# A change to a kernel

A Trainium2 kernel in Tile. Each change is traced through the code before it is run; then its result is given, and at the end why.

## The inputs

From the reference program:

~~~python
D_MODEL = 2048
BATCH = 1
SEQ = 256
DEPTH = 1
LRU_WIDTH = D_MODEL
LRU_HEADS = 16
LRU_HEAD_DIM = LRU_WIDTH // LRU_HEADS
CONV_W = 4
LRU_C = 8.0
HEAD_DIM = 128
N_Q_HEADS = 16
N_KV_HEADS = 4
GQA_GROUP = N_Q_HEADS // N_KV_HEADS
WINDOW = 128
ATTN_WIDTH = N_Q_HEADS * HEAD_DIM
KV_WIDTH = N_KV_HEADS * HEAD_DIM
N_BRANCHES = 2
C_IN = 2 * LRU_WIDTH + ATTN_WIDTH + 2 * KV_WIDTH + N_BRANCHES * D_MODEL
SPLITS = tuple(np.cumsum([LRU_WIDTH, LRU_WIDTH, ATTN_WIDTH, KV_WIDTH, KV_WIDTH]).tolist())
FFN_HIDDEN = int(math.ceil(8 * D_MODEL / 3 / 256) * 256)
N_MOD = 6
EPS = 1e-6
kernel_name = "hybrid_rglru_swa_sink_adaln_block"
_drawn_inputs = setup_inputs
def setup_inputs(seed: int = 0) -> dict:
    key = jax.random.key(seed)
    ks = jax.random.split(key, 24)
    f32 = jnp.float32
    def nrm(k, shape, scale):
        return jax.random.normal(k, shape, f32) * scale
    a0 = jax.random.uniform(ks[11], (DEPTH, LRU_WIDTH), f32, 0.9, 0.999)
    p0 = a0 ** (1.0 / LRU_C)
    lru_lambda = jnp.log(p0) - jnp.log1p(-p0)
    return {
        "x": nrm(ks[0], (BATCH, SEQ, D_MODEL), 1.0),
        "c": nrm(ks[1], (BATCH, D_MODEL), 1.0),
        "ada_w": nrm(ks[2], (DEPTH, D_MODEL, N_MOD * D_MODEL), D_MODEL ** -0.5),
        "ada_b": nrm(ks[3], (DEPTH, N_MOD * D_MODEL), 0.01),
        "norm1_g": 1.0 + nrm(ks[4], (DEPTH, D_MODEL), 0.02),
        "w_in": nrm(ks[5], (DEPTH, D_MODEL, C_IN), D_MODEL ** -0.5),
        "b_in": nrm(ks[6], (DEPTH, C_IN), 0.01),
        "conv_w": nrm(ks[7], (DEPTH, CONV_W, LRU_WIDTH), CONV_W ** -0.5),
        "conv_b": nrm(ks[8], (DEPTH, LRU_WIDTH), 0.01),
        "lru_wa": nrm(ks[9], (DEPTH, LRU_HEADS, LRU_HEAD_DIM, LRU_HEAD_DIM), LRU_HEAD_DIM ** -0.5),
        "lru_ba": nrm(ks[10], (DEPTH, LRU_WIDTH), 0.01),
        "lru_wx": nrm(ks[12], (DEPTH, LRU_HEADS, LRU_HEAD_DIM, LRU_HEAD_DIM), LRU_HEAD_DIM ** -0.5),
        "lru_bx": nrm(ks[13], (DEPTH, LRU_WIDTH), 0.01),
        "lru_lambda": lru_lambda,
        "sinks": nrm(ks[14], (DEPTH, N_Q_HEADS), 0.5),
        "w_lru_out": nrm(ks[15], (DEPTH, LRU_WIDTH, D_MODEL), LRU_WIDTH ** -0.5),
        "w_attn_out": nrm(ks[16], (DEPTH, ATTN_WIDTH, D_MODEL), ATTN_WIDTH ** -0.5),
        "w_o": nrm(ks[17], (DEPTH, D_MODEL, D_MODEL), D_MODEL ** -0.5),
        "norm2_g": 1.0 + nrm(ks[18], (DEPTH, D_MODEL), 0.02),
        "w_ffn_in": nrm(ks[19], (DEPTH, D_MODEL, 2 * FFN_HIDDEN), D_MODEL ** -0.5),
        "w_ffn_out": nrm(ks[20], (DEPTH, FFN_HIDDEN, D_MODEL), FFN_HIDDEN ** -0.5),
        "final_g": 1.0 + nrm(ks[21], (D_MODEL,), 0.02),
    }
def setup_inputs(seed=0):
    import zlib
    import numpy as np
    out = dict(_drawn_inputs(seed))
    spreads = {}
    factors = {'ada_b': 2.782,
     'norm1_g': 4.259,
     'b_in': 4.816,
     'conv_b': 5.821,
     'lru_ba': 40.35,
     'lru_bx': 27.97,
     'sinks': 7.97,
     'norm2_g': 4.583,
     'final_g': 7.701}
    for name, (base, spread) in spreads.items():
        noise = np.random.default_rng([zlib.crc32(name.encode()), seed]).standard_normal(out[name].shape)
        drawn = base * np.exp(spread * noise) if base else spread * noise
        out[name] = __import__('jax').numpy.asarray(drawn.astype(out[name].dtype))
    for name, factor in factors.items():
        out[name] = (out[name] * factor).astype(out[name].dtype)
    return out
~~~

## The kernel

This version passes the check below. Parts that the changes do not touch are left out, as marked.

~~~python
import math
from contextlib import ExitStack
import concourse.bass as bass
import concourse.tile as tile
from concourse import mybir
from concourse.masks import make_identity
from concourse._compat import with_exitstack
F32 = mybir.dt.float32
F32R = mybir.dt.float32r
AF = mybir.ActivationFunctionType
ALU = mybir.AluOpType
AX = mybir.AxisListType
PSUM = bass.MemoryType.PSUM
P = 128
D = 2048
S = 256
NK = D // P
HID = 5632
NH = HID // P
EPS = 1e-6
NEG = -1.0e30
QK = 128 ** -0.5
CH = 1024
V_C, V_N1, V_N2 = 0, 16, 32
V_BIN = 48
V_CW = V_BIN + 88
V_CB = V_CW + 64
V_BA, V_BX, V_LAM = V_CB + 16, V_CB + 32, V_CB + 48
V_ADA = V_CB + 64
V_SINK = V_ADA + 96
NV = V_SINK + 16
SL_U, SL_LG, SL_Q, SL_K, SL_V, SL_GL, SL_GA = 0, 4, 8, 12, 13, 14, 18
ADA_T = (0, 1, 2, 3, 4)
AHEAD, N_HI, N_LO, N_ADA, N_B4 = 6, 4, 3, 2, 25
N_K = 1
N_WARM = (6, 15, 5)
N_PIECES, N_F, K_FIRST = 3, 4, 2
H_0 = 2.0
H_US = 0.07
AHEAD_T = 2.5
SLACK = (2.0, 2.0)
LATE = 1.0
T_START = (31.0, 33.0)
N_SPARE = 5
T_PE, T_DVE, T_ACT, T_DMA = 2.62 / 1024, 1.13 / 1024, 0.95 / 1024, 1.46 / 1024
@with_exitstack
def hybrid_layer(
    ctx: ExitStack, tc, vecs, x_t, ada_k, ada_t, ada_g, w_in, bv_row, bm_row, bg_row, lru_w, w_lru, w_att, w_o,
    w_f1, w_f2a, w_f2b, w_f2c, fg_row, out,
):
    nc = tc.nc
    ctx.enter_context(tc.manual_schedule())
    const = ctx.enter_context(tc.tile_pool(name="const", bufs=1))
    wp = ctx.enter_context(tc.tile_pool(name="wp", bufs=1))
    hp = ctx.enter_context(tc.tile_pool(name="hp", bufs=1))
    bp = ctx.enter_context(tc.tile_pool(name="bp", bufs=N_B4))
    ap_ = ctx.enter_context(tc.tile_pool(name="ap", bufs=1))
    sp = ctx.enter_context(tc.tile_pool(name="sp", bufs=2))
    ps_w = ctx.enter_context(tc.tile_pool(name="ps_w", bufs=4, space=PSUM))
    ps_m = ctx.enter_context(tc.tile_pool(name="ps_m", bufs=4, space=PSUM))
    dp = ctx.enter_context(tc.tile_pool(name="dp", bufs=1, space=bass.MemoryType.DRAM))
    used = {"b4": 0, "m": 0}
    room = {"b4": N_B4 - 1, "m": 4}
    def free(b4=0, m=0):
        used["b4"] -= b4
        used["m"] -= m
    def b4(name, dt=F32, shape=(4, S)):
        used["b4"] += 1
        return bp.tile([P, *shape], dt, tag="b4", name=name)
    def wtile(name):
        return ps_w.tile([P, 2, S], F32, tag="w", name=name)
    def mtile(name):
        used["m"] += 1
        return ps_m.tile([P, 512], F32, tag="m", name=name)
    def f32(ap):
        return ap.bitcast(F32)
    def rows(t):
        return slice(t * P, (t + 1) * P)
    def early_root():
        nc.scalar.activation(sp.tile([P, 1], F32, tag="st", name="early"), eps_t, AF.Sqrt)
    vec = const.tile([P, NV], F32, name="vec")
    nc.sync.dma_start(vec, vecs)
    def load_x(name):
        ts = []
        for q in range(4):
            t = b4(f"{name}{q}")
            nc.sync.dma_start(t, x_t[:, 4 * q:4 * q + 4, :])
            ts.append(t)
        return ts
    xT = load_x("xT")
    first = [b4(f"ak{i}", F32, (NK // 2, P)) for i in range(2)]
    for i in range(2):
        nc.sync.dma_start(first[i], ada_k[i])
    ones = const.tile([P, P], F32, name="ones")
    nc.vector.memset(ones, 1.0)
    eps_t = const.tile([P, 1], F32, name="eps_t")
    nc.vector.memset(eps_t, EPS)
    ident = const.tile([P, P], F32, name="ident")
    make_identity(nc, ident)
    def keep_warm(n):
        warm = mtile("warm")
        for _ in range(n):
            nc.tensor.matmul(warm[:, 0:P], lhsT=ones, rhs=ones, start=True, stop=True)
        free(m=1)
    keep_warm(N_WARM[0])
    cact = const.tile([P, NK], F32, name="cact")
    nc.scalar.activation(cact, vec[:, V_C:V_C + NK], AF.Silu)
    early_root()
    crow = ap_.tile([P, D], F32, tag="pal", name="crow")
    c_ps = []
    for i in range(4):
        cs = slice(i * 512, (i + 1) * 512)
        nc.vector.tensor_tensor(
            crow[:, cs].rearrange("p (j n) -> p j n", n=P), ident.unsqueeze(1).broadcast_to([P, 4, P]),
            cact[:, 4 * i:4 * i + 4].unsqueeze(2).broadcast_to([P, 4, P]), op=ALU.mult,
        )
        c_ps.append(mtile(f"c_ps{i}"))
        nc.tensor.matmul(c_ps[i], lhsT=ones, rhs=crow[:, cs], start=True, stop=True)
    sqx = [b4(f"sqx{q}") for q in range(4)]
    def squares(q):
        for h in ((slice(0, 4),) if q < 3 else (slice(0, 2), slice(2, 4))):
            nc.scalar.activation(sqx[q][:, h, :], xT[q][:, h, :], AF.Square)
        a = sqx[q]
        for n in (2, 1):
            nc.vector.tensor_tensor(a[:, 0:n, :], a[:, 0:n, :], a[:, n:2 * n, :], op=ALU.add)
        if q in (1, 2):
            nc.vector.tensor_tensor(a[:, 0, :], a[:, 0, :], sqx[q - 1][:, 0, :], op=ALU.add)
    def c_rows(a, b):
        for i in range(a, b):
            nc.vector.tensor_copy(crow[:, i * 512:(i + 1) * 512], c_ps[i])
            free(m=1)
    keep_warm(N_WARM[1])
    c_rows(0, 1)
    squares(0)
# ... lines 135 to 138 left out
    squares(3)
    sc_ps = wtile("sc_ps")[:, 0, 0:P]
    def sum_first(a, b):
        for k in range(a, b):
            nc.tensor.matmul(
                sc_ps, lhsT=cact[:, k:k + 1].broadcast_to([P, P]), rhs=first[k // 8][:, k % 8, :],
                start=k == 0, stop=k == NK - 1,
            )
    clock = {"pe": 0.0, "dve": 0.0, "act": 0.0, "dma": 0.0, "slack": SLACK[0]}
    def charge(dve=0.0, act=0.0):
        clock["dve"] = max(clock["dve"], clock["pe"]) + dve
        clock["act"] = max(clock["act"], clock["pe"]) + act
    def load_time(cols):
        clock["dma"] = max(clock["dma"], clock["pe"]) + cols * T_DMA
        return clock["dma"] + 2
# ... lines 154 to 156 left out
    def run_posts():
        for g in list(posts):
            try:
                charge(*next(g))
            except StopIteration:
                posts.remove(g)
    class Side:
        def __init__(self, gen, most=1):
            self.gen, self.most = gen, most
            self.cost = next(gen)
        def fits(self):
            c = self.cost
            return all(n == 0 or used[k] + n <= room[k] for k, n in zip(("b4", "m"), c[2:4])) and (len(c) < 5 or c[4]())
        def advance(self, force=False):
            if self.cost is None or not (force or self.fits()):
                return False
            charge(*self.cost[:2])
            self.cost = next(self.gen, None)
            return True
        def finish_to(self, there):
            while not there():
                assert self.advance(True)
        def finish(self, meanwhile):
            while self.cost is not None:
                if not self.advance():
                    clock["pe"] += 1
                    meanwhile()
    def run_sides(end):
        for s in sides:
            for _ in range(s.most):
                if s.cost is None:
                    break
                if max(clock["dve"], clock["pe"]) + s.cost[0] > end + clock["slack"]:
                    if s.fits():
                        return
                    break
                if max(clock["act"], clock["pe"]) + s.cost[1] > end + clock["slack"] or not s.advance():
                    break
    items = []
    live = {}
    at = {"load": 0, "hi": 0, "lo": 0}
    def do_load(i):
        src, cols = items[i][0], items[i][1]
        raw = wp.tile([P, CH], F32, tag="raw", name=f"raw{i}", bufs=AHEAD - 1)
        nc.sync.dma_start(raw[:, :cols], src)
        live[i] = [raw, None, None, load_time(cols)]
    def do_hi(i):
        cols, keep = items[i][1], items[i][4]
        if keep:
            hi = b4(f"hi{i}", F32R, (CH,))
        else:
            hi = wp.tile([P, CH], F32R, tag="hi", name=f"hi{i}", bufs=N_HI)
        nc.scalar.copy(hi[:, :cols], live[i][0][:, :cols])
        clock["act"] = max(clock["act"], live[i][3])
        charge(0, cols * T_ACT)
        live[i][1], live[i][3] = hi, clock["act"]
    def do_lo(i):
        cols, keep = items[i][1], items[i][4]
        if keep:
            lo = b4(f"lo{i}", F32R, (CH,))
        else:
            lo = wp.tile([P, CH], F32R, tag="lo", name=f"lo{i}", bufs=N_LO)
        raw, hi = live[i][0], live[i][1]
        nc.vector.tensor_tensor(lo[:, :cols], raw[:, :cols], f32(hi[:, :cols]), op=ALU.subtract)
        clock["dve"] = max(clock["dve"], live[i][3])
        charge(cols * T_DVE, 0)
        live[i][2], live[i][3] = lo, clock["dve"]
        live[i][0] = None
    def upto(what, fn, n):
        while at[what] < min(n, len(items)):
            fn(at[what])
            at[what] += 1
    def step(i):
# ... lines 230 to 242 left out
        if post is not None:
            posts.append(post())
    def in_rows_of(bank):
        return bank.rearrange("p j n -> p (j n)")
    def mm3(ps, l, r, start, stop):
        (lh, ll), (rh, rl) = l, r
        nc.tensor.matmul(ps, lhsT=lh, rhs=rh, start=start, stop=False, skip_group_check=True)
        nc.tensor.matmul(ps, lhsT=lh, rhs=rl, start=False, stop=False, skip_group_check=True)
        nc.tensor.matmul(ps, lhsT=ll, rhs=rh, start=False, stop=stop, skip_group_check=True)
    def add_slab(slab, name, act, k0, k1, post, in_rows=False, before=None, late=0):
        banks = []
        def products(a, b):
            def go(hi, lo):
                if a == k0 + late and before is not None:
                    before()
                if a == k0:
                    banks.extend(wtile(f"{name}_{k0}_{i}") for i in range(2))
                parts = [(kt, f) for kt in range(a, b) for f in range(2 if in_rows else 4)]
                if b == k1:
                    parts.sort(key=lambda p: p[1])
                for kt, f in parts:
                    first, last = kt == k0, kt == k1 - 1
                    ah, al = act(kt)
                    c0 = (kt - a) * 512
                    if in_rows:
                        w = (hi[:, c0:c0 + 512], lo[:, c0:c0 + 512])
                        mm3(banks[f].rearrange("p j n -> p (j n)"), (ah[:, rows(f)], al[:, rows(f)]), w, first, last)
                    else:
                        cs = slice(c0 + f * P, c0 + (f + 1) * P)
                        mm3(banks[f // 2][:, f % 2, :], (hi[:, cs], lo[:, cs]), (ah, al), first and f % 2 == 0, last)
            return go
        for a in range(k0, k1, 2):
            b = min(a + 2, k1)
            items.append((
                slab[:, a * 512:b * 512], (b - a) * 512, products(a, b), (lambda: post(banks)) if b == k1 else None,
                False, 1,
            ))
    modc = const.tile([P, 6, NK], F32, name="modc")
    class Halves:
        def __init__(self, srcs):
            self.srcs, self.got, self.n, self.own = srcs, [], 0, 0
            self.spare, self.limit, self.ahead = lambda: False, len(srcs), AHEAD_T
        def fetch(self):
            while self.n < min(len(self.srcs), self.limit) and clock["dma"] < clock["pe"] + self.ahead:
                if self.own < N_ADA:
                    t = wp.tile([P, CH], F32, tag="araw", name=f"aw{self.n}", bufs=N_ADA)
# ... lines 289 to 298 left out
        def here(self):
            return bool(self.got) and self.got[0][2] < clock["pe"] + LATE
        def take(self):
            t, kind, _ = self.got.pop(0)
            if kind == "own":
                self.own -= 1
            else:
                free(b4=1)
            return t
    cols_done = set()
# ... lines 309 to 329 left out
    h_both = hp.tile([P, NK, 2, S], F32R, tag="h", name="h_both")
    h_hi, h_lo = h_both[:, :, 0, :], h_both[:, :, 1, :]
    def hact(kt):
        while kt not in h_done:
            if not hmod.advance() and not ada.advance():
                clock["pe"] += 1
                halves.fetch()
        return h_hi[:, kt, :], h_lo[:, kt, :]
    normed = set()
    h_done = set()
    def x_norm(kt, n):
        x = xT[kt // 4][:, kt % 4:kt % 4 + n, :]
        nc.vector.tensor_tensor(x, x, rx.unsqueeze(1).broadcast_to([P, n, S]), op=ALU.mult)
        normed.update(range(kt, kt + n))
    hx = {}
    def h_f32(kt):
        tj = hx[kt] = sp.tile([P, S], F32, tag="t2", name=f"hx{kt}")
        nc.scalar.activation(
            tj, xT[kt // 4][:, kt % 4, :], AF.Identity, bias=modc[:, 0, kt:kt + 1], scale=modc[:, 1, kt:kt + 1],
        )
    def h_low(kt):
        nc.vector.tensor_tensor(h_lo[:, kt, :], hx[kt], f32(h_hi[:, kt, :]), op=ALU.subtract)
        h_done.add(kt)
    def modulated():
        for kt in range(2):
# ... lines 355 to 363 left out
        for kt in range(2, NK):
# ... lines 365 to 373 left out
        free(b4=4)
        make_mask()
    START = [s + g for g in range(4) for s in (SL_U, SL_LG)] + [SL_K, SL_V] + list(range(SL_Q, SL_Q + 4))
    ready = set()
    acc, ga = {}, {}
    def start_post(i, s):
        def post(banks):
            if i == 0:
                acc[s] = b4(f"acc{s}")
            a = acc[s]
            if i > 0:
                for b in range(2):
                    a2 = a[:, 2 * b:2 * b + 2, :]
                    nc.vector.tensor_tensor(a2, banks[b], a2, op=ALU.add)
                yield 1.2, 0
            elif s == SL_V:
                for b in range(2):
                    nc.vector.tensor_tensor(
                        a[:, 2 * b:2 * b + 2, :], banks[b], bvb[0].rearrange("p (j n) -> p j n", n=S), op=ALU.add
                    )
                yield 1.2, 0
            else:
                for f in range(4):
                    v = V_BIN + 4 * s + f
                    nc.scalar.activation(a[:, f, :], banks[f // 2][:, f % 2, :], AF.Identity, bias=vec[:, v:v + 1])
                yield 0, 1.6
            if i == 0 and s == SL_V:
                free(b4=1)
            if i == N_PIECES - 1:
                ready.add(s)
        return post
    def piece_ready(i):
        def before():
            if i == N_PIECES - 1:
                sides[:0] = mix
                halves.spare = lambda: False
                clock["slack"] = SLACK[1]
        return before
    bvb = []
    def load_bias():
        bvb.append(b4("bvb", F32, (512,)))
        nc.sync.dma_start(bvb[0], bv_row.partition_broadcast(P))
    class First:
        def __init__(self, slabs):
            self.slabs, self.w, self.banks = slabs, {}, []
        def load(self, kt):
            for n, s in enumerate(self.slabs):
                if n % 2 == 0:
                    t = b4(f"wf{kt}{n}", F32, (2, 512))
                self.w[kt, n] = t[:, n % 2, :]
                nc.sync.dma_start(t[:, n % 2, :], w_in[s][:, kt * 512:(kt + 1) * 512])
# ... lines 425 to 437 left out
        def post(self, n):
            for _ in start_post(0, self.slabs[n])(self.banks[n]):
                pass
            if n > 1:
                free(m=2)
# ... lines 443 to 465 left out
    def ada_rows():
# ... lines 467 to 471 left out
        pa = ap_.tile([P, D], F32, tag="pal", name="pa")
        nc.gpsimd.memset(pa, 0.0)
        nc.sync.dma_start(pa[0:1, :], bg_row)
        for kt in range(NK):
# ... lines 476 to 491 left out
    nsp = const.tile([P, NK], F32, name="nsp")
    psp = const.tile([P, NK], F32, name="psp")
    def decay(_):
        lam = vec[:, V_LAM:V_LAM + NK]
        e_ = sp.tile([P, NK], F32, tag="sm", name="e_")
        z_ = sp.tile([P, NK], F32, tag="sm2", name="z_")
        w_ = sp.tile([P, NK], F32, tag="sm3", name="w_")
# ... lines 499 to 502 left out
        nc.scalar.activation(z_, z_, AF.Exp, scale=-1.0)
# ... lines 504 to 522 left out
    def lru(g):
# ... lines 524 to 541 left out
        waiting = []
        def sigmoids():
            for ps, dst, i, vb in waiting:
                for j in range(2):
                    h = 4 * g + 2 * i + j
                    nc.scalar.activation(dst[:, 2 * i + j, :], ps[:, j, :], AF.Sigmoid, bias=vec[:, vb + h:vb + h + 1])
            waiting.clear()
            free(m=2)
        for i in range(2):
# ... lines 551 to 553 left out
            for w, dst, vb in ((0, r, V_BA), (1, ig, V_BX)):
                ps = mtile(f"lr{g}{w}{i}").rearrange("p (j n) -> p j n", n=S)
                for j in range(2):
# ... lines 557 to 559 left out
                    )
                waiting.append((ps, dst, i, vb))
        free(b4=1)
        yield 0, 1.4
# ... lines 564 to 586 left out
        free(b4=5)
# ... lines 588 to 593 left out
        free(b4=1)
        y_hi[g], y_lo[g] = yh, yl
    masks = []
    def make_mask():
        mask = sp.tile([P, 256], F32, tag="rx", name="mask", bufs=1)
        masks.append(mask)
        nc.vector.memset(mask, 0.0)
        nc.gpsimd.affine_select(
            out=mask[:, 0:P], in_=mask[:, 0:P], compare_op=ALU.is_gt, fill=NEG, base=0,
            pattern=[[1, P]], channel_multiplier=-1,
        )
        nc.gpsimd.affine_select(
            out=mask[:, P:256], in_=mask[:, P:256], compare_op=ALU.is_ge, fill=NEG, base=0,
            pattern=[[-1, P]], channel_multiplier=1,
        )
    at_hi, at_lo = {}, {}
    def attention(g):
# ... lines 611 to 615 left out
        for blk in range(2):
# ... lines 617 to 639 left out
            mx = sp.tile([P, 4], F32, tag="mx", name=f"mx{g}{blk}")
            nm = sp.tile([P, 4], F32, tag="nm", name=f"nm{g}{blk}")
            den = sp.tile([P, 4], F32, tag="den", name=f"den{g}{blk}")
            es = sp.tile([P, 4], F32, tag="es", name=f"es{g}{blk}")
# ... lines 644 to 650 left out
            for j in range(4):
                nc.scalar.activation(sc[:, j, :], sc[:, j, :], AF.Exp, bias=nm[:, j:j + 1], accum_out=den[:, j:j + 1])
            yield 0.8 + 0.3 * blk, 0
            nc.vector.tensor_tensor(den, den, es, op=ALU.add)
            nc.vector.reciprocal(den, den)
            for j in range(4):
                nc.vector.tensor_scalar(sc[:, j, :], sc[:, j, :], den[:, j:j + 1], None, op0=ALU.mult)
            yield 0, 0, 0, blk + 1
            pts, pTs = [], []
            for kb in range(blk + 1):
                pt = mtile(f"pt{g}{blk}{kb}")
                for j in range(4):
                    nc.tensor.transpose(pt[:, j * P:(j + 1) * P], sc[:, j, kb * P:(kb + 1) * P], ident)
                pts.append(pt)
            yield 0, 0.55 * (blk + 1)
            for kb in range(blk + 1):
                pT = sp.tile([P, 512], F32, tag="t2", name=f"pT{g}{blk}{kb}")
                nc.scalar.copy(pT, pts[kb])
                pTs.append(pT)
            free(m=blk + 1)
            yield 0, 0, 0, 1
            po = mtile(f"o{g}{blk}")
            for kb in range(blk + 1):
                nc.tensor.matmul(po, lhsT=vt[:, kb, g * P:(g + 1) * P], rhs=pTs[kb], start=kb == 0, stop=kb == blk)
            pov = po.rearrange("p (j n) -> p j n", n=P)
            dst = slice(blk * P, (blk + 1) * P)
            yield 0, 0.55
            nc.scalar.copy(oh[:, :, dst], pov)
            yield 0.6, 0
            nc.vector.tensor_tensor(ol[:, :, dst], pov, f32(oh[:, :, dst]), op=ALU.subtract)
            free(m=1)
        free(b4=2)
        at_hi[g], at_lo[g] = oh, ol
    def mixers(todo):
        for f, g in todo:
            yield from f(g)
    gl, m_hi, m_lo = {}, {}, {}
    bias = {}
    def load_gate_bias(s):
        def before():
            bias[s] = sp.tile([P, 512], F32, tag="bm", name=f"bm{s}", bufs=1)
            nc.sync.dma_start(bias[s], bm_row[(s - SL_GL) * 512:(s - SL_GL + 1) * 512].partition_broadcast(P))
        return before
    def gate_post(s, i, to):
        def post(banks):
            dst, b = b4(f"gate{s}", F32, (2, 512)), bias.pop(s)
            for t in range(2):
                nc.vector.tensor_tensor(dst[:, t, :], in_rows_of(banks[t]), b, op=ALU.add)
            yield 1.4, 0
            nc.scalar.activation(dst, dst, AF.Sigmoid)
            to[i] = dst
            yield 0, 1.1
        return post
    def gated(banks, g):
        for t in range(2):
            nc.vector.tensor_tensor(g[:, t, :], in_rows_of(banks[t]), g[:, t, :], op=ALU.mult)
    def lru_post(s):
        def post(banks):
            if s == 3:
                free(b4=8)
                halves.spare = lambda: len(halves.got) - halves.own < N_SPARE and (
                    len(at_lo) == 4 or used["b4"] + 4 <= room["b4"]
                )
            gated(banks, gl[s])
            yield 1.4, 0
        return post
    def turned(rows_, name):
        pts = [mtile(f"{name}{i}").rearrange("p (j n) -> p j n", n=S) for i in range(2)]
        for j in range(4):
            for t in range(2):
                nc.tensor.transpose(pts[j // 2][:, j % 2, rows(t)], rows_[:, t, j * P:(j + 1) * P], ident)
        return pts
    def parts_of(pts, hi, lo):
        for i in range(2):
            nc.scalar.copy(hi[:, 2 * i:2 * i + 2, :], pts[i])
        yield 0, 1.2
        for i in range(2):
            nc.vector.tensor_tensor(lo[:, 2 * i:2 * i + 2, :], pts[i], f32(hi[:, 2 * i:2 * i + 2, :]), op=ALU.subtract)
        free(m=2)
        yield 1.4, 0
    def att_post(s):
        def post(banks):
            gated(banks, ga[s])
            yield 1.4, 0
            nc.vector.tensor_tensor(ga[s], ga[s], gl[s], op=ALU.add)
            yield 1.13, 0
            yield 0, 0
            pts = turned(ga[s], f"mt{s}")
            yield 0, 0
            mh, ml = b4(f"mh{s}", F32R), b4(f"ml{s}", F32R)
            yield from parts_of(pts, mh, ml)
            m_hi[s], m_lo[s] = mh, ml
            free(b4=2)
        return post
    def force(g):
        return any([m.advance() for m in mix])
    def of(his, los, until=None):
        def act(kt):
            g = kt // 4
            while until is not None and g not in los:
                assert until(g), (used, [x.cost for x in mix])
            while until is None and g not in los:
                run_posts()
            return his[kt // 4][:, kt % 4, :], los[kt // 4][:, kt % 4, :]
        return act
    for i in range(4):
        add_slab(w_in[SL_GL + i], f"wgl{i}", hact, 0, NK, gate_post(SL_GL + i, i, gl), True, load_gate_bias(SL_GL + i), 4)
    yact = of(y_hi, y_lo, lambda g: force(g))
    aact = of(at_hi, at_lo, lambda g: force(g))
    for s in range(4):
        add_slab(w_lru[s], f"wl{s}", yact, 0, NK, lru_post(s), True)
    for i in range(4):
        add_slab(w_in[SL_GA + i], f"wga{i}", hact, 0, NK, gate_post(SL_GA + i, i, ga), True, load_gate_bias(SL_GA + i), 4)
    for s in range(4):
        add_slab(w_att[s], f"wa{s}", aact, 0, NK, att_post(s), True)
    x1d = dp.tile([S, D], F32, name="x1d")
    x1T, second = [], {}
    def o_post(s):
        def post(banks):
            if s == 0:
                x1T.extend(load_x("x1T"))
                second["fs"] = b4("fs2")
            if s == 3:
                second_norm(banks)
                return
            if s == 2:
                early_root()
            yield 0, 0
            for f in range(4):
                xf = x1T[s][:, f, :]
                nc.vector.scalar_tensor_tensor(
                    xf, banks[f // 2][:, f % 2, :], modc[:, 2, 4 * s + f:4 * s + f + 1], xf,
                    op0=ALU.mult, op1=ALU.add,
                )
            yield 1.3, 0
            sq = b4(f"sq{s}")
            nc.scalar.activation(sq, x1T[s], AF.Square)
            yield 0, 0.95
            nc.vector.tensor_reduce(second["fs"][:, s, :], sq.rearrange("p k s -> p s k"), axis=AX.X, op=ALU.add)
            yield 1.14, 0
        return post
    mact = of(m_hi, m_lo)
    def x_first():
        ada.finish(halves.fetch)
    for s in range(4):
        add_slab(w_o[s], f"wo{s}", mact, 0, NK, o_post(s), before=x_first if s == 3 else None)
    pts = {}
    def rows_of(i, of_w=False):
        s, t = divmod(i, 2)
        pt = wtile(f"ptx{i}").rearrange("p j n -> p (j n)") if of_w else mtile(f"ptx{i}")
        for j in range(4):
            nc.tensor.transpose(pt[:, j * P:(j + 1) * P], x1T[s][:, j, rows(t)], ident)
        pts[i] = (pt, 0 if of_w else 1)
    def rows_out(i):
        s, t = divmod(i, 2)
        pt, m = pts.pop(i)
        xr = b4(f"xr{i}", F32, (512,))
        nc.scalar.copy(xr, pt)
        nc.sync.dma_start(x1d[rows(t), s * 512:(s + 1) * 512], xr)
        free(b4=1, m=m)
    h2 = {}
    def second_norm(banks):
        sides[:] = [ada_ffn]
        fs = second["fs"]
        both = h2["both"] = hp.tile([P, NK, 2, S], F32R, tag="h", name="h2_both")
        hh, hl = both[:, :, 0, :], both[:, :, 1, :]
        ps = mtile("r2_ps")[:, 0:S]
        for s in range(3):
            nc.tensor.matmul(ps, lhsT=ones, rhs=fs[:, s, :], start=s == 0, stop=False, skip_group_check=True)
        sq = b4("sq3")
        for f in range(4):
            xf = x1T[3][:, f, :]
            nc.vector.scalar_tensor_tensor(
                xf, banks[f // 2][:, f % 2, :], modc[:, 2, 12 + f:13 + f], xf, op0=ALU.mult, op1=ALU.add
            )
            nc.scalar.activation(sq[:, f, :], xf, AF.Square)
        for f in range(4):
            nc.tensor.matmul(ps, lhsT=ones, rhs=sq[:, f, :], start=False, stop=f == 3, skip_group_check=True)
        r2 = b4("r2")[:, 0, :]
        nc.scalar.activation(r2, ps, AF.Sqrt, bias=eps_t, scale=1.0 / D)
        nc.vector.reciprocal(r2, r2)
        free(m=1)
        for i in range(6):
            rows_of(i, i in (3, 4))
        for i in range(4):
            rows_out(i)
            if i < 2:
                rows_of(6 + i)
        def scaled(p):
            for kt in (2 * p, 2 * p + 1):
                xk = x1T[kt // 4][:, kt % 4, :]
                nc.vector.scalar_tensor_tensor(xk, xk, modc[:, 4, kt:kt + 1], r2, op0=ALU.mult, op1=ALU.mult)
        def high(p):
            for kt in (2 * p, 2 * p + 1):
                nc.scalar.activation(
                    hh[:, kt, :], x1T[kt // 4][:, kt % 4, :], AF.Identity, bias=modc[:, 3, kt:kt + 1]
                )
        def low(p):
            for kt in (2 * p, 2 * p + 1):
                nc.vector.scalar_tensor_tensor(
                    hl[:, kt, :], x1T[kt // 4][:, kt % 4, :], modc[:, 3, kt:kt + 1], f32(hh[:, kt, :]),
                    op0=ALU.add, op1=ALU.subtract,
                )
        def rest():
            for p in range(NK // 2):
                if 0 < p < 4:
                    rows_out(4 + p)
                for stage, ahead in ((low, 2), (scaled, 3), (high, 3)):
                    if p + ahead < NK // 2:
                        stage(p + ahead)
                yield 1.33, 1.4
        scaled(0)
        high(0)
        rows_out(4)
        low(0)
        scaled(1)
        high(1)
        low(1)
        scaled(2)
        high(2)
        charge(3.5, 1.6)
        posts.append(rest())
    f_hi, f_lo, silu = {}, {}, {}
    def h2act(kt):
        return h2["both"][:, kt, 0, :], h2["both"][:, kt, 1, :]
    def gate_f_post(s):
        def post(banks):
            sg = silu[s] = b4(f"sg{s}", F32, (2, 512))
            for t in range(2):
                nc.scalar.activation(sg[:, t, :], in_rows_of(banks[t]), AF.Silu)
            yield 0, 1.3
        return post
    def up_f_post(s):
        def post(banks):
            sg = silu.pop(s)
            for t in range(2):
                nc.vector.tensor_tensor(sg[:, t, :], in_rows_of(banks[t]), sg[:, t, :], op=ALU.mult)
            yield 1.4, 0
            yield 0, 0
            pts = turned(sg, f"ft{s}_")
            yield 0, 0
            fh, fl = b4(f"fh{s}", F32R), b4(f"fl{s}", F32R)
            yield from parts_of(pts, fh, fl)
            f_hi[s], f_lo[s] = fh, fl
        return post
    for s in range(11):
        add_slab(w_f1[s], f"fg{s}", h2act, 0, NK, gate_f_post(s), True)
        add_slab(w_f1[11 + s], f"fu{s}", h2act, 0, NK, up_f_post(s), True)
    fact = of(f_hi, f_lo)
    fin = {}
    def last_first():
        ada_ffn.finish(streams[-1].fetch)
        last = hp.tile([P, 4, D], F32, tag="h", name="last")
        fin["x2"], fin["fg"] = last[:, 0:2, :], last[:, 2, :]
        fin["ss"] = const.tile([P, 2, 5], F32, name="ss3")
        for n in range(3):
            for t in range(2):
                pool, tag = ((ps_w, "w"), (ps_m, "m"))[n // 2]
                fin[t, n] = pool.tile([P, 512], F32, tag=tag, name=f"pf{t}{n}")
    def fetch_last():
        yield 0, 0
        nc.sync.dma_start(fin["fg"], fg_row.partition_broadcast(P))
        for t in range(2):
            yield 0, 0
            nc.sync.dma_start(fin["x2"][:, t, :], x1d[rows(t), :])
    N_HOLD = 4
    EARLY = NH - 2 * N_HOLD
    def out_products(jobs, t2=(0, 1), hold=None, after=None):
        def go(hi, lo):
            if hold is not None:
                hold.extend((hi, lo, j) for j in jobs)
            if jobs[0][0] == 0 and jobs[0][1] == 0:
                last_first()
                sides.append(Side(fetch_last()))
            for t in t2:
                for kt in sorted({j[0] for j in jobs}):
                    ah, al = fact(kt)
                    mine = [j for j in jobs if j[0] == kt]
                    for k, (l, w) in enumerate(((ah, hi), (ah, lo), (al, hi))):
                        for _, n, c0 in mine:
                            if (t, n) not in fin:
                                fin[t, n] = mtile(f"pl{t}")
                            nc.tensor.matmul(
                                fin[t, n], lhsT=l[:, rows(t)], rhs=w[:, c0:c0 + 512], start=kt == 0 and k == 0,
                                stop=kt == (EARLY if (t, n) == (1, 3) else NH) - 1 and k == 2,
                            )
            if after is not None:
                after()
        return go
    def add_block(t, ps, c0, cols, dst=None):
        x2 = fin["x2"][:, t, c0:c0 + cols]
        y = sp.tile([P, 512], F32, tag="t2", name=f"y{t}_{c0}")[:, :cols]
        nc.vector.tensor_tensor(y, ps, bcs[5][:, c0:c0 + cols], op=ALU.mult)
        dst = x2 if dst is None else dst
        nc.vector.tensor_tensor(dst, y, x2, op=ALU.add)
        return y, dst
    def residual(t, n):
        y, x2 = add_block(t, fin[t, n], n * 512, 512)
        yield
        nc.scalar.activation(y, x2, AF.Square, accum_out=fin["ss"][:, t, n:n + 1])
    def first_blocks():
        for n in range(3):
            for t in range(2):
                g = residual(t, n)
                next(g)
                yield 1.2, 0
                next(g, None)
                yield 0, 0.7
        for t in range(2):
            x2 = fin["x2"][:, t, :3 * 512]
            nc.vector.tensor_tensor(x2, x2, fin["fg"][:, :3 * 512], op=ALU.mult)
            yield 1.7, 0
    for kt in range(0, NH, 2):
        for i in range(2):
            items.append((w_f2a[kt + i], CH, out_products([(kt + i, 0, 0), (kt + i, 1, 512)]), None, False, 1))
        items.append((
            w_f2b[kt // 2], CH, out_products([(kt, 2, 0), (kt + 1, 2, 512)]),
            first_blocks if kt == NH - 2 else None, False, 1,
        ))
    held = []
    def root(t, ss, bias):
        r = sp.tile([P, 1], F32, tag="r3", name=f"r3{t}")
        nc.scalar.activation(r, ss, AF.Sqrt, bias=bias, scale=1.0 / D)
        return r
    def finish_first():
        for _ in residual(0, 3):
            pass
        st = sp.tile([P, 1], F32, tag="st", name="st30")
        nc.vector.tensor_reduce(st, fin["ss"][:, 0, 0:4], axis=AX.X, op=ALU.add)
        r = root(0, st, eps_t)
        nc.vector.reciprocal(r, r)
        x2, fg, o = fin["x2"][:, 0, :], fin["fg"], out[rows(0), :]
# ... lines 983 to 987 left out
    def early_rows():
        add_block(1, fin[1, 3], 3 * 512, 512)
        early_root()
        yield 1.2, 0
    def last_rows():
        for i in range(2):
            ps = fin["late", i] = wtile(f"late{i}")[:, 0, :]
            for n, (hi, lo, (kt, _, c0)) in enumerate(held):
                mm3(
                    ps, [a[:, rows(1)] for a in fact(kt)], [w[:, c0 + i * 256:c0 + (i + 1) * 256] for w in (hi, lo)],
                    n == 0, n == len(held) - 1,
                )
    def finish_last():
# ... lines 1001 to 1006 left out
        nc.scalar.activation(y, z, AF.Square, accum_out=ss[:, 4:5])
        pre = sp.tile([P, 1], F32, tag="st", name="st31")
# ... lines 1009 to 1024 left out
    for kt in range(0, NH, 2):
# ... lines 1026 to 1039 left out
    halves = Halves([
        ada_t[ADA_T.index(m), kt, :, j * CH:(j + 1) * CH] for group in cols for j in range(2) for m, kt in group
    ])
    ada = Side(ada_cols(cols, halves), 3)
    hmod = Side(modulated(), 2)
    def fetch_to(n):
        halves.spare, halves.limit, halves.ahead = lambda: halves.n < n, n, 1e9
        halves.fetch()
    fetch_to(2)
# ... lines 1049 to 1051 left out
    sum_first(0, NK // 2)
    ssc = mtile("ssc")
    for t in range(2):
        for q in (2, 3):
            nc.tensor.matmul(
                ssc[:, t:t + 1], lhsT=sqx[q][:, 0, rows(t)], rhs=ones[:, 0:1], start=q == 2, stop=q == 3,
                skip_group_check=True,
            )
    rc = sp.tile([P, 2], F32, tag="rc", name="rc")
    nc.scalar.activation(rc, ssc[:, 0:2], AF.Sqrt, bias=eps_t, scale=1.0 / D)
    free(m=1)
    sum_first(NK // 2, NK)
    def until(cols):
        while not cols <= cols_done:
            ada.advance(True)
    ada.advance(True)
    ada.advance(True)
    nc.vector.reciprocal(rc, rc)
    diag = sqx[0][:, 2, :]
    nc.vector.tensor_scalar(diag[:, rows(0)], ident, rc[:, 0:1], None, op0=ALU.mult)
    nc.scalar.activation(diag[:, rows(1)], ident, AF.Copy, scale=rc[:, 1:2])
    rx_ps = mtile("rx_ps")[:, 0:S]
    nc.tensor.matmul(rx_ps, lhsT=ones, rhs=diag, start=True, stop=True)
    keep_warm(N_WARM[2])
    rx = sp.tile([P, S], F32, tag="rx", name="rx", bufs=1)
    nc.scalar.copy(rx, rx_ps)
    dst = modc[:, 1, 0:1]
    nc.vector.tensor_tensor_reduce(
        out=sqx[0][:, 1, 0:P], in0=sc_ps, in1=ident, op0=ALU.mult, op1=ALU.add, scale=1.0,
        scalar=vec[:, V_ADA + NK:V_ADA + NK + 1], accum_out=dst,
    )
    nc.vector.scalar_tensor_tensor(dst, dst, 1.0, vec[:, V_N1:V_N1 + 1], op0=ALU.add, op1=ALU.mult)
    cols_done.add((1, 0))
    until({(0, 0)})
    x0 = xT[0][:, 0, :]
    nc.vector.scalar_tensor_tensor(x0, x0, dst, rx_ps, op0=ALU.mult, op1=ALU.mult)
    hx[0] = sp.tile([P, S], F32, tag="t2", name="hx0")
    nc.vector.tensor_scalar(hx[0], x0, modc[:, 0, 0:1], None, op0=ALU.add)
    normed.update((0, 1))
    free(b4=6, m=1)
    for n in range(N_F):
        begin.products(0, n)
    for _ in range(3):
        hmod.advance(True)
    upto("load", do_load, 2)
    until({(0, 1), (1, 1)})
    hmod.advance(True)
    fetch_to(10)
    for n in range(N_F):
# ... lines 1101 to 1104 left out
    upto("lo", do_lo, 1)
    hmod.advance(True)
    for n in range(2):
        begin.post(n)
# ... lines 1109 to 1118 left out
    halves.spare = lambda: len(halves.got) - halves.own < N_SPARE
    halves.limit, halves.ahead = len(halves.srcs), AHEAD_T
    streams.append(halves)
    sides.extend((hmod, ada, ada_ffn))
    for i in range(len(items)):
        step(i)
    finish_first()
    finish_last()
def _layout(i):
    import numpy as np
    f = lambda n: np.asarray(i[n])
    col = lambda v: v.reshape(-1, P).T
    def slabs(w):
        n = w.shape[1] // 512
        return w.reshape(NK, P, n, 512).transpose(2, 1, 0, 3).reshape(n, P, NK * 512)
    def pairs(w):
        return w.reshape(NH // 2, 2, P, 512).transpose(0, 2, 1, 3).reshape(NH // 2, P, CH)
    ada_w, ada_b = f("ada_w")[0], f("ada_b")[0]
    vecs = np.concatenate(
        [col(f("c")[0]), col(f("norm1_g")[0]), col(f("norm2_g")[0]), col(f("b_in")[0])]
        + [col(f("conv_w")[0, k]) for k in range(4)]
        + [col(f("conv_b")[0]), col(f("lru_ba")[0]), col(f("lru_bx")[0]), col(f("lru_lambda")[0]), col(ada_b)]
        + [np.broadcast_to(f("sinks")[0], (P, 16))],
        axis=1,
    )
    a_t = np.stack([ada_w[:, m * D:(m + 1) * D].T.reshape(NK, P, D) for m in ADA_T])
    lru = np.stack([f("lru_wa")[0], f("lru_wx")[0]]).reshape(2, 4, 4, P, P).transpose(1, 3, 0, 2, 4)
    w2 = f("w_ffn_out")[0]
    a_k = ada_w[:, D:D + P].reshape(2, NK // 2, P, P).transpose(0, 2, 1, 3)
    made = {
        "vecs": vecs, "x_t": f("x")[0].T.reshape(NK, P, S).transpose(1, 0, 2), "ada_k": a_k,
        "ada_t": a_t, "ada_g": ada_w[:, 5 * D:].reshape(NK, P, D),
        "w_in": slabs(f("w_in")[0]), "bv_row": f("b_in")[0, 6656:7168], "bm_row": f("b_in")[0, 7168:], "bg_row": ada_b[None, 5 * D:], "lru_w": lru,
        "w_lru": slabs(f("w_lru_out")[0]), "w_att": slabs(f("w_attn_out")[0]), "w_o": slabs(f("w_o")[0]),
        "w_f1": slabs(f("w_ffn_in")[0]), "w_f2a": w2[:, :CH].reshape(NH, P, CH),
        "w_f2b": pairs(w2[:, CH:CH + 512]), "w_f2c": pairs(w2[:, CH + 512:]),
        "fg_row": f("final_g"),
    }
    return {k: np.ascontiguousarray(v) for k, v in made.items()}
def kernel(**inputs):
    import concourse.bacc as _bacc
    from concourse.bass_utils import run_bass_kernel_spmd as _run
    nc = _bacc.Bacc("TRN2", target_bir_lowering=False, num_devices=1)
    arrays, args = {}, []
    for name, a in _layout(inputs).items():
        arrays[f"in_{name}_dram"] = a
        args.append(
            nc.dram_tensor(f"in_{name}_dram", a.shape, mybir.dt.from_np(a.dtype), kind="ExternalInput").ap()
        )
    args.append(nc.dram_tensor("out_dram", (S, D), F32, kind="ExternalOutput").ap())
    with tile.TileContext(nc) as tc:
        hybrid_layer(tc, *args)
    r = _run(nc, [arrays], core_ids=[0])
    return r.results[0]["out_dram"].reshape(1, S, D)
~~~

## The check

Each version is built for the chip and then run in the instruction-level simulator with its race detector on. The run must end, and the outputs must be finite and agree with the reference within bounds. A version can fail by a data race, a semaphore race, a deadlock, NaN or inf, wrong values, a read of memory that it has not written, or a refusal by the build. The simulator fills memory that was never written with NaN and refuses most reads of bytes that still belong to an earlier tile. Tile gives a tile its slot at its first write; tiles of one tag take their slots in the order in which the code first writes them, while other ready work may be reordered; a deadlock over slots is found when the kernel is built.

## Change 1, to the kernel above

~~~diff
--- before.py
+++ after.py
@@ -34,6 +34,7 @@
 AHEAD, N_HI, N_LO, N_ADA, N_B4 = 6, 4, 3, 2, 25
 N_K = 1
 N_WARM = (6, 15, 5)
+N_WARM_2 = (2, 5)
 N_PIECES, N_F, K_FIRST = 3, 4, 2
 H_0 = 2.0
 H_US = 0.07
@@ -45,7 +46,7 @@
 T_PE, T_DVE, T_ACT, T_DMA = 2.62 / 1024, 1.13 / 1024, 0.95 / 1024, 1.46 / 1024
 @with_exitstack
 def hybrid_layer(
-    ctx: ExitStack, tc, vecs, x_t, ada_k, ada_t, ada_g, w_in, bv_row, bm_row, bg_row, lru_w, w_lru, w_att, w_o,
+    ctx: ExitStack, tc, vecs, x_t, x_r, ada_k, ada_t, ada_g, w_in, bv_row, bm_row, bg_row, lru_w, w_lru, w_att, w_o,
     w_f1, w_f2a, w_f2b, w_f2c, fg_row, out,
 ):
     nc = tc.nc
@@ -761,112 +762,142 @@
         add_slab(w_lru[s], f"wl{s}", yact, 0, NK, lru_post(s), True)
     for i in range(4):
         add_slab(w_in[SL_GA + i], f"wga{i}", hact, 0, NK, gate_post(SL_GA + i, i, ga), True, load_gate_bias(SL_GA + i), 4)
+    g1 = []
+    g1d = dp.tile([NK, P], F32, name="g1d")
+    def gate_rows():
+        while not {(2, kt) for kt in range(NK)} <= cols_done:
+            ada.advance(True)
+        ps = mtile("g1_ps")
+        nc.tensor.transpose(ps[0:NK, 0:P], modc[:, 2, :], ident)
+        row = sp.tile([P, S], F32, tag="t2", name="g1_row")
+        nc.scalar.copy(row[0:NK, 0:P], ps[0:NK, 0:P])
+        free(m=1)
+        nc.sync.dma_start(g1d, row[0:NK, 0:P])
+        for i in range(2):
+            g1.append(b4(f"g1{i}", F32, (CH,)))
+            nc.sync.dma_start(
+                g1[i], g1d[8 * i:8 * i + 8, :].rearrange("k p -> (k p)").partition_broadcast(P)
+            )
     for s in range(4):
         add_slab(w_att[s], f"wa{s}", aact, 0, NK, att_post(s), True)
     x1d = dp.tile([S, D], F32, name="x1d")
-    x1T, second = [], {}
+    xr, x1T, pts = [], {}, {}
+    ss2 = const.tile([P, 2, 4], F32, name="ss2")
+    def load_rows():
+        for s in range(4):
+            xr.append(b4(f"xr{s}", F32, (2, 512)))
+            nc.sync.dma_start(xr[s], x_r[:, s * 512:(s + 1) * 512].rearrange("(t p) n -> p t n", p=P))
+    def w_o_first():
+        load_rows()
+        gate_rows()
+    def keep_rows(s):
+        nc.sync.dma_start(x1d[:, s * 512:(s + 1) * 512].rearrange("(t p) n -> p t n", p=P), xr[s])
+    def g1_of(s):
+        return g1[s // 2][:, s % 2 * 512:(s % 2 + 1) * 512]
     def o_post(s):
         def post(banks):
-            if s == 0:
-                x1T.extend(load_x("x1T"))
-                second["fs"] = b4("fs2")
             if s == 3:
                 second_norm(banks)
                 return
             if s == 2:
                 early_root()
-            yield 0, 0
-            for f in range(4):
-                xf = x1T[s][:, f, :]
-                nc.vector.scalar_tensor_tensor(
-                    xf, banks[f // 2][:, f % 2, :], modc[:, 2, 4 * s + f:4 * s + f + 1], xf,
-                    op0=ALU.mult, op1=ALU.add,
-                )
-            yield 1.3, 0
-            sq = b4(f"sq{s}")
-            nc.scalar.activation(sq, x1T[s], AF.Square)
-            yield 0, 0.95
-            nc.vector.tensor_reduce(second["fs"][:, s, :], sq.rearrange("p k s -> p s k"), axis=AX.X, op=ALU.add)
-            yield 1.14, 0
+            y = b4(f"yo{s}", F32, (2, 512))
+            for t in range(2):
+                nc.vector.tensor_tensor(y[:, t, :], in_rows_of(banks[t]), g1_of(s), op=ALU.mult)
+            yield 1.4, 0
+            nc.vector.tensor_tensor(xr[s], xr[s], y, op=ALU.add)
+            yield 1.13, 0
+            for t in range(2):
+                nc.scalar.activation(y[:, t, :], xr[s][:, t, :], AF.Square, accum_out=ss2[:, t, s:s + 1])
+            keep_rows(s)
+            free(b4=1)
+            yield 0, 1.6
         return post
     mact = of(m_hi, m_lo)
     def x_first():
         ada.finish(halves.fetch)
     for s in range(4):
-        add_slab(w_o[s], f"wo{s}", mact, 0, NK, o_post(s), before=x_first if s == 3 else None)
-    pts = {}
-    def rows_of(i, of_w=False):
-        s, t = divmod(i, 2)
-        pt = wtile(f"ptx{i}").rearrange("p j n -> p (j n)") if of_w else mtile(f"ptx{i}")
-        for j in range(4):
-            nc.tensor.transpose(pt[:, j * P:(j + 1) * P], x1T[s][:, j, rows(t)], ident)
-        pts[i] = (pt, 0 if of_w else 1)
-    def rows_out(i):
-        s, t = divmod(i, 2)
-        pt, m = pts.pop(i)
-        xr = b4(f"xr{i}", F32, (512,))
-        nc.scalar.copy(xr, pt)
-        nc.sync.dma_start(x1d[rows(t), s * 512:(s + 1) * 512], xr)
-        free(b4=1, m=m)
+        add_slab(w_o[s], f"wo{s}", mact, 0, NK, o_post(s), True, (w_o_first, None, None, x_first)[s])
+    def turn(p, of_w=False):
+        pt = wtile(f"pt{p}") if of_w else mtile(f"pt{p}").rearrange("p (j n) -> p j n", n=S)
+        for j in range(2):
+            for t in range(2):
+                c = (2 * p + j) % 4 * P
+                nc.tensor.transpose(pt[:, j, rows(t)], xr[p // 2][:, t, c:c + P], ident)
+        pts[p] = (pt, 0 if of_w else 1)
+    def turned_copy(p, eng):
+        pt, m = pts.pop(p)
+        x1T[p] = b4(f"x1T{p}", F32, (2, S))
+        eng(x1T[p], pt)
+        free(m=m)
     h2 = {}
     def second_norm(banks):
         sides[:] = [ada_ffn]
-        fs = second["fs"]
         both = h2["both"] = hp.tile([P, NK, 2, S], F32R, tag="h", name="h2_both")
         hh, hl = both[:, :, 0, :], both[:, :, 1, :]
-        ps = mtile("r2_ps")[:, 0:S]
-        for s in range(3):
-            nc.tensor.matmul(ps, lhsT=ones, rhs=fs[:, s, :], start=s == 0, stop=False, skip_group_check=True)
-        sq = b4("sq3")
-        for f in range(4):
-            xf = x1T[3][:, f, :]
-            nc.vector.scalar_tensor_tensor(
-                xf, banks[f // 2][:, f % 2, :], modc[:, 2, 12 + f:13 + f], xf, op0=ALU.mult, op1=ALU.add
-            )
-            nc.scalar.activation(sq[:, f, :], xf, AF.Square)
-        for f in range(4):
-            nc.tensor.matmul(ps, lhsT=ones, rhs=sq[:, f, :], start=False, stop=f == 3, skip_group_check=True)
-        r2 = b4("r2")[:, 0, :]
-        nc.scalar.activation(r2, ps, AF.Sqrt, bias=eps_t, scale=1.0 / D)
-        nc.vector.reciprocal(r2, r2)
-        free(m=1)
-        for i in range(6):
-            rows_of(i, i in (3, 4))
-        for i in range(4):
-            rows_out(i)
-            if i < 2:
-                rows_of(6 + i)
-        def scaled(p):
-            for kt in (2 * p, 2 * p + 1):
-                xk = x1T[kt // 4][:, kt % 4, :]
-                nc.vector.scalar_tensor_tensor(xk, xk, modc[:, 4, kt:kt + 1], r2, op0=ALU.mult, op1=ALU.mult)
+        for p in range(4):
+            turn(p)
+        y = b4("yo3", F32, (2, 512))
+        for t in range(2):
+            nc.vector.tensor_tensor(y[:, t, :], in_rows_of(banks[t]), g1_of(3), op=ALU.mult)
+            nc.vector.tensor_tensor(xr[3][:, t, :], xr[3][:, t, :], y[:, t, :], op=ALU.add)
+            nc.scalar.activation(y[:, t, :], xr[3][:, t, :], AF.Square, accum_out=ss2[:, t, 3:4])
+            if t == 0:
+                turned_copy(0, nc.scalar.copy)
+        keep_rows(3)
+        turn(4, True)
+        sr = sp.tile([P, 2], F32, tag="rc", name="sr")
+        turned_copy(1, nc.vector.tensor_copy)
+        nc.vector.tensor_reduce(sr, ss2, axis=AX.X, op=ALU.add)
+        nc.scalar.activation(sr, sr, AF.Sqrt, bias=eps_t, scale=1.0 / D)
+        nc.vector.reciprocal(sr, sr)
+        turn(5)
+        turn(6)
+        r2, diag = b4("r2")[:, 0, :], y[:, 0, 0:S]
+        nc.vector.tensor_scalar(diag[:, rows(0)], ident, sr[:, 0:1], None, op0=ALU.mult)
+        nc.scalar.activation(diag[:, rows(1)], ident, AF.Copy, scale=sr[:, 1:2])
+        r2_ps = wtile("r2_ps")[:, 0, :]
+        keep_warm(N_WARM_2[0])
+        nc.tensor.matmul(r2_ps, lhsT=ones, rhs=diag, start=True, stop=True)
+        keep_warm(N_WARM_2[1])
+        def scaled(p, r):
+            if p in pts:
+                (pt, m), x1T[p] = pts.pop(p), b4(f"x1T{p}", F32, (2, S))
+            else:
+                pt, m = x1T[p], 0
+            for j in range(2):
+                nc.vector.scalar_tensor_tensor(
+                    x1T[p][:, j, :], pt[:, j, :], modc[:, 4, 2 * p + j:2 * p + j + 1], r, op0=ALU.mult, op1=ALU.mult
+                )
+            free(m=m)
         def high(p):
-            for kt in (2 * p, 2 * p + 1):
-                nc.scalar.activation(
-                    hh[:, kt, :], x1T[kt // 4][:, kt % 4, :], AF.Identity, bias=modc[:, 3, kt:kt + 1]
-                )
+            for j in range(2):
+                kt = 2 * p + j
+                nc.scalar.activation(hh[:, kt, :], x1T[p][:, j, :], AF.Identity, bias=modc[:, 3, kt:kt + 1])
         def low(p):
-            for kt in (2 * p, 2 * p + 1):
+            for j in range(2):
+                kt = 2 * p + j
                 nc.vector.scalar_tensor_tensor(
-                    hl[:, kt, :], x1T[kt // 4][:, kt % 4, :], modc[:, 3, kt:kt + 1], f32(hh[:, kt, :]),
+                    hl[:, kt, :], x1T[p][:, j, :], modc[:, 3, kt:kt + 1], f32(hh[:, kt, :]),
                     op0=ALU.add, op1=ALU.subtract,
                 )
         def rest():
+            turn(7)
             for p in range(NK // 2):
-                if 0 < p < 4:
-                    rows_out(4 + p)
-                for stage, ahead in ((low, 2), (scaled, 3), (high, 3)):
-                    if p + ahead < NK // 2:
-                        stage(p + ahead)
+                if p + 2 < NK // 2:
+                    low(p + 2)
+                if p + 3 < NK // 2:
+                    scaled(p + 3, r2)
+                    high(p + 3)
                 yield 1.33, 1.4
-        scaled(0)
+        scaled(0, r2_ps)
         high(0)
-        rows_out(4)
+        nc.scalar.copy(r2, r2_ps)
         low(0)
-        scaled(1)
+        scaled(1, r2)
         high(1)
         low(1)
-        scaled(2)
+        scaled(2, r2)
         high(2)
         charge(3.5, 1.6)
         posts.append(rest())
@@ -1146,7 +1177,7 @@
     w2 = f("w_ffn_out")[0]
     a_k = ada_w[:, D:D + P].reshape(2, NK // 2, P, P).transpose(0, 2, 1, 3)
     made = {
-        "vecs": vecs, "x_t": f("x")[0].T.reshape(NK, P, S).transpose(1, 0, 2), "ada_k": a_k,
+        "vecs": vecs, "x_t": f("x")[0].T.reshape(NK, P, S).transpose(1, 0, 2), "x_r": f("x")[0], "ada_k": a_k,
         "ada_t": a_t, "ada_g": ada_w[:, 5 * D:].reshape(NK, P, D),
         "w_in": slabs(f("w_in")[0]), "bv_row": f("b_in")[0, 6656:7168], "bm_row": f("b_in")[0, 7168:], "bg_row": ada_b[None, 5 * D:], "lru_w": lru,
         "w_lru": slabs(f("w_lru_out")[0]), "w_att": slabs(f("w_attn_out")[0]), "w_o": slabs(f("w_o")[0]),
~~~

### Trace

1. Hunks in order.
- `N_WARM_2 = (2, 5)`: two counts for `keep_warm`, which uses PSUM tag "m".
- New argument `x_r`, filled in `_layout` with `f("x")[0]`, shape (256, 2048), in the same position as the parameter.
- `gate_rows`: a `g1_ps` bank (tag "m"), a "t2" tile, DRAM tile `g1d` [16, 128], two b4 tiles `g1`.
- `load_rows`, `keep_rows`, `o_post`: x1 is kept in rows, in four b4 tiles `xr`, with sums in `ss2` [P, 2, 4]. The w_o slabs are now `in_rows`.
- `turn` and `turned_copy`: eight transposed pairs, tag "m" or "w", into eight b4 tiles `x1T`.
- `second_norm`: new order of transposes, root, `diag`, `r2_ps` (tag "w"), two `keep_warm` calls, then `scaled`/`high`/`low`/`rest`.

2. `gate_rows`. The transpose takes `modc[:, 2, :]`, [128, 16], and writes `ps[0:NK, 0:P]`, [16, 128] fp32, 512 bytes of one bank. All 16 columns exist first: `while not {(2, kt) ...} <= cols_done: ada.advance(True)`. `ada_cols` is left out, but the replaced code read the same `modc[:, 2, ...]` as the finished gate. The copy covers rows 0:16, and the DMA sends exactly `row[0:NK, 0:P]`. `g1d[8 * i:8 * i + 8, :]` flattened gives 1024 values in column order k*128+p, broadcast to 128 partitions into a (CH,) tile. The write and read of `g1d` go through a tracked DRAM tile, so the broadcast waits for the write.

3. `o_post`, s = 0. `banks` in rows are [token, 512 columns] for t = 0, 1. `g1_of(0)` is `g1[0][:, 0:512]`; s = 3 gives `g1[1][:, 512:1024]`. `tensor_tensor` takes one PSUM and one SBUF input, which is legal. `xr[s]` is loaded by `w_o_first` before the first product of slab 0. Square writes `ss2[:, t, s:s+1]`, and s = 3 fills column 3, so the reduce over four columns reads only written ones. `keep_rows` stores the updated row tile to `x1d`; the later read of `x1d` is of a tracked tile too.

4. b4 slots at the end of w_o: `m_hi` and `m_lo` 8, `xr` 4, `g1` 2, `yo3` 1, `r2` 1, `x1T` 8, which is 24 of 25 even before the m parts, last read by slab 3, give theirs back. Fetch extras exist, but the eight m slots are released by matmuls already queued ahead. No cycle is visible there.

5. Operands of `scaled`. For p = 0: `x1T[0]` in SBUF and `r2_ps` in PSUM, one PSUM input. For p = 2: `pt` in PSUM and `r2` in SBUF. The Trainium skill's PSUM page allows a VectorE instruction one PSUM tensor input, and each call has one. `modc[:, 4, ...]` is a pointer scalar.

6. Tag "w", four banks: wo3 holds two at `second_norm`. `turn(4, True)` takes one of wo2's and `r2_ps` the other. wo2's post reads its banks in its first trip, and slab 3 has eight items behind it. Two "w" tiles were used here before as well.

7. Tag "m", four banks. First writes in code order: `pt0`, `pt1`, `pt2`, `pt3` fill slots 0 to 3. `turned_copy(0, nc.scalar.copy)` reads `pt0`, and `turned_copy(1, nc.vector.tensor_copy)` reads `pt1`. `turn(5)` then takes slot 0 and `turn(6)` slot 1. Live now: `pt2`, `pt3`, `pt5`, `pt6`. All four slots are full.

8. Next on "m": `keep_warm(N_WARM_2[0])`, whose `warm = mtile("warm")` is a fifth tile, written by two TensorE matmuls. Which read gives it a slot? `pt2` is read only by `scaled(2, r2)`, `pt3` by `scaled(3, r2)`, `pt5` and `pt6` by `scaled(5)` and `scaled(6)` in `rest`. Every one of them takes `r2`.

9. What makes `r2`? `nc.scalar.copy(r2, r2_ps)`, and `r2_ps` is written by `nc.tensor.matmul(r2_ps, lhsT=ones, rhs=diag, ...)`. That line stands after `keep_warm(N_WARM_2[0])` on the same TensorE stream. So: the warm matmul needs `pt2`'s slot; `pt2` is released by `scaled(2)`; `scaled(2)` needs `r2`; `r2` needs the `r2_ps` matmul; that matmul is queued behind the warm one. The cycle closes.

10. Could an earlier read break it? `free(m=1)` in `keep_warm` only changes the Python count, and `mtile` checks no limit. The early use `keep_warm(N_WARM[1])` also asks for a fifth bank, with `c_ps0` to `c_ps3` live, but `c_rows(0, 1)` reads `c_ps0` on VectorE and needs no later TensorE work, so that wait ends. Here the release does need later TensorE work. `turn(7)` is placed in `rest`, behind `scaled(2)`, which fits a count of four full slots at this point.

11. Could the `r2_ps` matmul be moved ahead of the blocked warm one? It is of another tag and its `diag` becomes ready, so a free scheduler could. The kernel enters `tc.manual_schedule()`, and its clock model places each instruction by hand, which points to code order per engine. This is the one point not settled by printed lines. The second `keep_warm(N_WARM_2[1])` comes after `r2_ps` and alone would be harmless.

12. Remaining: `diag` is `y[:, 0, 0:S]`, written after the Squares that used `y`, a tracked overlap. `sr` uses tag "rc" at the same shape. `rest` takes `turn(7)` after `scaled(2)`, and `high`/`low` follow `scaled` for every p up to 7.

13. Weighing: values, operands and the other pools trace clean. The fault is the fifth "m" bank in front of the matmul on which all four releases depend. With TensorE in code order it is certain on every run, and a slot deadlock is found at the build. The forecast is a deadlock; the doubt left is whether ready TensorE work may overtake the blocked warm matmul.

Verdict before the run: it deadlocks (chance of passing: 24 in 100).

### Result

The version deadlocked.

~~~text
DeadlockException: Deadlock detected!
Tile warm_8050 (needed by I-8051, InstMatmult from kernel.py::104) is waiting for a slot of tag 'm' of pool 'ps_m' (bufs=4); all of that tag's slots are held by pt2_8005, pt3_8010, pt5_8036, pt6_8041.
Tile raw283_8140 (needed by I-8141, InstDMACopy from kernel.py::202) is waiting for a slot of tag 'raw' of pool 'wp' (bufs=5); all of that tag's slots are held by raw278_7940, raw279_7958, raw280_7976, raw281_8078, raw282_8110.
If the tiles on a line above must be live at the same time, raise bufs= for their tag or give some of them another tag.
  line 1200, in kernel: with tile.TileContext(nc) as tc:
~~~

## Trying a fix

Steps 7 to 9 found this: `warm_8050` is the `warm` tile of `keep_warm(N_WARM_2[0])`, and pt2, pt3, pt5 and pt6 hold all four 'm' slots. The raw283 line is likely downstream. A repair must leave one bank free until the `r2_ps` matmul; delaying `turn(6)` does so.

~~~diff
--- before.py
+++ after.py
@@ -853,5 +853,4 @@
         nc.vector.reciprocal(sr, sr)
         turn(5)
-        turn(6)
         r2, diag = b4("r2")[:, 0, :], y[:, 0, 0:S]
         nc.vector.tensor_scalar(diag[:, rows(0)], ident, sr[:, 0:1], None, op0=ALU.mult)
@@ -861,4 +860,5 @@
         nc.tensor.matmul(r2_ps, lhsT=ones, rhs=diag, start=True, stop=True)
         keep_warm(N_WARM_2[1])
+        turn(6)
         def scaled(p, r):
             if p in pts:
~~~

With pt2, pt3 and pt5 live, both warm tiles use the bank that `turned_copy(1, nc.vector.tensor_copy)` releases, one after the other, and pt6 takes it next. Every release that `turn(5)` and the two warm tiles need precedes the `r2_ps` matmul, and `turn(7)` still waits only for `scaled(2)`. No tile is added and `scaled(6)` still follows its transpose. What remains is a second fault, in the b4 slots or the row layout, that the deadlock hid. Chance of passing: 85 in 100.

The patched version passed the check.

The run confirms that the build orders all instructions and that the checked values agree; the patched version was not run on a chip. The patch cures the fault for the check. It gives up only the early place of the `turn(6)` transposes, now behind both warm calls. "A repair must leave one bank free until the `r2_ps` matmul" is too strong: warming only after that matmul would also break the cycle.

## Why change 1 failed

The rule comes from the setup: tiles of one tag get slots in the order of their first writes, so a tile's first write may not depend on a slot whose every possible release needs work kept behind that write, as later TensorE work was here.

Before the change, `second_norm` had no `keep_warm`, and the matmuls into its `r2_ps` stood before every row transpose, so `r2` never waited for a bank that a transposed tile held.

On a chip. The build stops while the instructions are being ordered, so no program exists and nothing reaches a chip.

The trace in hindsight. The forecast was right, and steps 7 to 9 decided it. Recounted: the 24 b4 tiles (8+4+2+1+1+8), the four "m" slots and the two "w" tiles agree with the code.

One remark is false: step 5 says that each call of `scaled` has one PSUM input, but `scaled(1, r2)` reads `x1T[1]` and `r2`, both in SBUF, so it has none; no call has more than one, and its conclusion stands.

Step 11 left open whether ready TensorE work may overtake the blocked matmul; the result shows that no reordering rescued this build. Its claim that the second call alone is harmless was not run: the patched version keeps both calls and frees a bank for them. Step 2 rested partly on the left-out `ada_cols`; the pass of the patched version agrees with it.

To carry over. When a change adds a tile on a tag whose slots are all held, list the last uses that release each holder, and check that at least one holder's release does not depend on work that must wait for the new tile's first write, such as work kept behind it on the same engine.
